# A change to a kernel

A Trainium2 kernel in raw Bass. Each change is traced through the code before it is run; then its result is given, and at the end why.

## The inputs

From the reference program:

~~~python
D_MODEL = 1024
BATCH = 1
SEQ = 128
DEPTH = 2
DEC_BATCH = 1
DEC_SEQ = 512
PAST_LEN = 128
GRID_W = 64
HEAD_DIM = 64
N_Q_HEADS = 8
N_KV_HEADS = 2
Q_PER_KV = N_Q_HEADS // N_KV_HEADS
ATTN_W = N_Q_HEADS * HEAD_DIM
KV_W = N_KV_HEADS * HEAD_DIM
WINDOW = 128
BLOCK = 128
ATTN_SCALE = 0.125
ROPE_THETA = 10000.0
NEG = -1e30
RWKV_HEADS = 4
RWKV_W = RWKV_HEADS * HEAD_DIM
DECAY_RANK = 64
ICLR_RANK = 64
GATE_RANK = 128
SHIFT_WIDTH = 3
DECAY_SCALE = 0.6065306597126334
GN_EPS = 64e-5
RWKV_IN_W = 3 * RWKV_W + GATE_RANK + 2 * DECAY_RANK + 2 * ICLR_RANK
RWKV_SPLITS = (RWKV_W, 2 * RWKV_W, 3 * RWKV_W, 3 * RWKV_W + GATE_RANK,
               3 * RWKV_W + GATE_RANK + 2 * DECAY_RANK)
FNET_GROUPS = 4
FNET_W = FNET_GROUPS * HEAD_DIM
MIX_W = ATTN_W + RWKV_W + FNET_W
IN_W = ATTN_W + 2 * KV_W + RWKV_IN_W + FNET_W
IN_SPLITS = (ATTN_W, ATTN_W + KV_W, ATTN_W + 2 * KV_W, ATTN_W + 2 * KV_W + RWKV_IN_W)
D_FF = -(-8 * D_MODEL // (3 * 256)) * 256
RMS_EPS = 1e-6
~~~

The reference program's inputs, by name, type and shape:

~~~text
x_prompt: float32 [1, 128, 1024]
x_sample: float32 [1, 512, 1024]
cache_k: float32 [1, 2, 128, 2, 64]
cache_v: float32 [1, 2, 128, 2, 64]
state_rwkv: float32 [1, 2, 2, 4, 64, 64]
c: float32 [1, 1024]
c_ctx: float32 [1024]
w_ada: float32 [2, 1024, 6144]
b_ada: float32 [2, 6144]
norm_mix_g: float32 [2, 1024]
norm_ffn_g: float32 [2, 1024]
w_in: float32 [2, 1024, 2176]
w_out: float32 [2, 1024, 1024]
attn_sink: float32 [2, 8]
rwkv_shift_w: float32 [2, 3, 1152]
rwkv_w0: float32 [2, 2, 256]
rwkv_w_up: float32 [2, 2, 64, 256]
rwkv_a0: float32 [2, 2, 256]
rwkv_a_up: float32 [2, 2, 64, 256]
rwkv_g_up: float32 [2, 128, 256]
rwkv_k_k: float32 [2, 256]
rwkv_k_a: float32 [2, 256]
rwkv_r_k: float32 [2, 4, 64]
rwkv_ln_g: float32 [2, 256]
rwkv_ln_b: float32 [2, 256]
ffn_w_in: float32 [2, 1024, 5632]
ffn_w_out: float32 [2, 2816, 1024]
norm_final_g: float32 [1024]
~~~

## The kernel

This version passes the check below. Parts that the changes do not touch are left out, as marked.

~~~python
import math
import numpy as np
import concourse.bass as bass
from concourse import mybir
from contextlib import ExitStack
D = 1024
NC_ = 128
NL = 512
T = NL + NC_
DEPTH = 2
KT = D // 128
DFF = 2816
# ... lines 13 to 17 left out
LCH = NL // CH
# ... lines 19 to 36 left out
def chunk_order():
    proj = [("rw", i) for i in range(5)] + [("q", 0), ("q", 1), ("k", 0), ("v", 0), ("fn", 0), ("fn", 1)]
    order = [(0, "ada", i) for i in range(4)]
    for l in range(DEPTH):
# ... lines 41 to 45 left out
        for now, then in zip(proj, proj[1:]):
            order.append((l,) + then)
# ... lines 48 to 69 left out
ADA_BLOCK = (0, 2, 1, 3) + tuple(range(4, 12))
NH = NL // 2
# ... lines 72 to 81 left out
UNITS = split_units()
# ... lines 83 to 113 left out
assert NITEM % 2 == 0 and len(ITEM_AT) == NITEM
# ... lines 115 to 138 left out
def chain_steps(group):
    per_chain = {}
    for p, ht, d, t in group:
        for hf in ((0, 1) if d == 0 else (1, 0)):
            per_chain.setdefault((ht, d), []).append((p, ht, d, t, hf, 2 * t + hf))
    return [step for steps in zip(*per_chain.values()) for step in steps]
# ... lines 145 to 155 left out
def state_plan():
    plan, n, cur = {}, 0, {}
    for g, group in enumerate(GROUPS):
        for p, ht, d, t in group:
            if g in (0, CTX_GROUP, 3):
                cur[(ht, d)] = (0, None)
        for (p, ht, d, t, hf, ck) in chain_steps(group):
            plan[(ht, g, d, ck)] = cur[(ht, d)]
            if needs_state(ck, d):
# ... lines 165 to 174 left out
class Signal:
# ... lines 176 to 180 left out
    def upto(self, l, n):
        assert l * self.per + n + self.primed > 0
# ... lines 183 to 194 left out
def build(nc, I, O):
# ... lines 196 to 200 left out
    MUL, ADD, SUB, MAX = ALU.mult, ALU.add, ALU.subtract, ALU.max
    ctx = ExitStack()
    with ctx:
        def sb(name, shape):
            return ctx.enter_context(nc.sbuf_tensor(name, shape, f32))
# ... lines 206 to 210 left out
        def sem(name):
            return ctx.enter_context(nc.semaphore(name))
        x = sb("x", [128, KT, T])
        ring = sb("ring", [128, SLOTS, SLOT_W])
        def over(name, shape, dt):
            with nc.sbuf_tensor(name, shape, dt) as t_:
# ... lines 217 to 224 left out
        masks = sb("masks", [128, 2, 128])
        lvl = sb("lvl", [128, 2, 6, 64])
        eye64 = sb("eye64", [128, 64])
# ... lines 228 to 245 left out
        end = sb("end", [128, 2, NCH])
# ... lines 247 to 259 left out
        with nc.sbuf_tensor("h", [128, KT, T], f32) as h, nc.sbuf_tensor("mix", [128, 25736], f32) as mix:
            pass
        def sbr(name, shape):
            return ctx.enter_context(nc.sbuf_tensor(name, shape, f32r))
        with ExitStack() as part:
            def sbp(name, shape):
                return part.enter_context(nc.sbuf_tensor(name, shape, f32r))
# ... lines 267 to 286 left out
        ident, swapm, onesD, ones64, mean64 = (mats[:, i, :] for i in range(5))
        def mixv(at, n):
            return mix[:, at:at + n]
        def rows(at, n):
            return mix[:, at:at + n * T].rearrange("p (a t) -> p a t", t=T)
        ush = rows(0, 9)
        qt = rows(5760, 4)
        kt = mixv(8320, T)
        vtok = mixv(8960, T)
        uf = rows(9600, 2)
        S2 = rows(S2_AT, 2)
        CC = rows(12160, 2)
        E0 = 13440
        raw = mix[:, E0:E0 + 1286].rearrange("p (a t) -> p a t", t=643)
        e01 = rows(E0, 2)
        KK = mixv(14726, T)
        rot = mixv(15366, T)
        PB = 16006
# ... lines 305 to 325 stand in the diff
        cx_table = mixv(24714, 256)
        chan_table, cos_table = dft_rows[:, 0:512], dft_rows[:, 512:512 + 2 * (NH + 1)]
        sin_table = dft_rows[:, 1026:1026 + 2 * (NH - 1)]
        turned_in = mix[:, 24200:24200 + 2 * NH].rearrange("p (a t) -> p a t", a=2)
        RAW_W = 516
        Pm = mix[:, PB:PB + 6 * RAW_W].rearrange("p (m g t) -> p m g t", m=3, g=2)
        PT = mix[:, PB + 6 * RAW_W:PB + 6 * RAW_W + 4096].rearrange("p (m c g t) -> p m c g t", m=4, c=4, g=2)
        dg = mix[:, PB + 6 * RAW_W + 4096:PB + 6 * RAW_W + 4608].rearrange("p (m g t) -> p m g t", m=2, g=2)
        inv_row = mixv(PB + 6 * RAW_W + 4608, 256).rearrange("p (m t) -> p m t", m=2)
        stout = ush[0:64, 7, 0:512].rearrange("p (h a t) -> p h a t", h=2, a=2)
        h1 = rows(S2_AT, 8)
        sq = ush[:, 4:6, :]
        a1 = ush[:, 7:9, :]
        row_of_out = (qt[:, 0, :], qt[:, 1, :], qt[:, 2, :], qt[:, 3, :],
                      ush[:, 2, :], ush[:, 3, :], uf[:, 0, :], uf[:, 1, :])
# ... lines 341 to 343 left out
        bonus_row = (ush[:, 0, :], BN1[:, :])
        row_of = ((h, 0, 2, 4, 6), (h1, 0, 2, 6, 4))
        xin = mix[:, 0:5 * D].rearrange("p (a t) -> p a t", a=5)
        crow = mix[0:16, 5 * D:5 * D + 128]
        xo = mix[:, 3840:3840 + 5 * D].rearrange("p (a t) -> p a t", a=5)
        grow = mix[:, 3840 + 5 * D:3840 + 6 * D]
        PS = ctx.enter_context(nc.psum_tensor("PS", [128, 8, 512], f32))
        ps = [PS[:, i, :] for i in range(8)]
# ... lines 352 to 408 left out
        prod_ps, lp_sb, diag_sb, t0_sb = (sig(x_, n2) for x_ in ("prod_ps", "lp_sb", "diag_sb", "t0_sb"))
# ... lines 410 to 453 left out
        def unit_weights(l, u):
            _, ck, g, nk = UNITS[u]
            n = CHUNK_AT[(l,) + ck]
# ... lines 457 to 474 left out
        def fast_slot(si, q):
            part = part_of(si)
            n = 7 * (si - FAST[part]) + q
            at = (n if part == 0 else n - 2) % 5
            if at < 3:
                both_ = [wsplit[:, 2048 - 1024 * at + 512 * i:2560 - 1024 * at + 512 * i].rearrange(
                    "p (k c) -> p k c", k=4) for i in range(2)]
            else:
                both_ = [(h_hi, h_lo)[at - 3][:, 0:4, TH + 128 * i:TH + 128 * i + 128] for i in range(2)]
# ... lines 484 to 492 left out
        def fast_in(q):
            first, second, left, right = slice(0, 4), slice(4, 8), slice(0, TH), slice(TH, T)
# ... lines 495 to 500 left out
        def params(e, l):
            e.wait_ge(par_ready.sem, par_ready.upto(l, 0))
            def prm(at, n, src):
                e.dma_start(prow[at:at + n, :], src.rearrange("(a p) -> a p", p=128)).then_inc(ld_prow[l], 16)
# ... lines 505 to 602 left out
        def _(e):
# ... lines 604 to 612 left out
            for l in range(DEPTH):
# ... lines 614 to 619 left out
                if l == 0:
                    e.dma_start(masks[:, :, :], I["t_masks"]).then_inc(ld_tab, 16)
                    e.dma_start(lvl[:, :, :, :], I["t_lvl"]).then_inc(ld_tab, 16)
# ... lines 623 to 642 left out
                for t in range(2):
                    nc.gpsimd.tensor_scalar(rate[t], ush[:, 2 + t, :], par[:, PR_KK + t:PR_KK + t + 1], None,
                                            MUL).then_inc(kk_raw(), 1)
                for t in range(2):
                    own.after(nc.gpsimd.tensor_tensor(bon[t], ush[:, t, :], ush[:, 2 + t, :], MUL))
# ... lines 648 to 650 left out
                    e.wait_ge(s0_ps.sem, s0_ps.upto(l, 2 * t))
                    for d in range(2):
                        for g in range(2):
                            e.dma_start(s0in[0:64, d, 64 * g:64 * g + 64],
                                        I["state_rwkv"][0, l, d, 2 * t + g]).then_inc(ld_state[t](16), 16)
                def by_r_and_rate(t):
                    e.wait_ge(exps_ready.sem, exps_ready.upto(l, t + 1))
                    taken(e, l, ("kinv", t))
                    rb = ush[:, t:t + 1, :].to_broadcast([128, 2, T])
                    kb = rate[t].unsqueeze(1).to_broadcast([128, 2, T])
                    H, A_, R_, K_, B_ = row_of[t]
                    nc.gpsimd.tensor_tensor(H[:, R_:R_ + 2, :], H[:, R_:R_ + 2, :], rb, MUL)
                    nc.gpsimd.tensor_tensor(H[:, A_:A_ + 2, :], H[:, A_:A_ + 2, :], kb, MUL).then_inc(ar_done(), 1)
                def unit_diagonals(g):
                    for n, (p, ht, d, t) in enumerate(GROUPS[g]):
                        e.wait_ge(lp_sb.sem, lp_sb.upto(l, 4 * g + n + 1))
                        nc.gpsimd.tensor_tensor(LP[p][:, :, BA, :], LP[p][:, :, BA, :],
                                                eye64[:, :].unsqueeze(1).to_broadcast([128, 2, 64]), ADD).then_inc(
                                                    diag_sb(), 1)
                state_in(0)
                by_r_and_rate(0)
                unit_diagonals(0)
                state_in(1)
                for g in range(1, 4):
                    unit_diagonals(g)
                e.wait_ge(fin_sb.sem, fin_sb.upto(l, 1))
                for t in range(2):
                    for d in range(2):
                        for g in range(2):
                            e.dma_start(O["new_s"][0, l, d, 2 * t + g],
                                        stout[:, t, d, 64 * g:64 * g + 64]).then_inc(fin_st(16), 16)
                unit_diagonals(4)
                def add_squares(la, which, k):
# ... lines 684 to 698 left out
        def _(e):
            mm = nc.tensor.matmul
            tr = nc.tensor.transpose
            e.wait_ge(ld_const, 16 * 3)
            tr(ps[6][:, 0:16], crow, ident[0:16, 0:16]).then_inc(xT_ps, 1)
            for t in range(5):
                e.wait_ge(ld_x[t], 16)
                for g in range(2):
# ... lines 707 to 709 left out
                    for k in range(4):
                        last = tr(ps[4 + n % 2][:, 128 * k:128 * k + 128],
                                  xin[:, t, 512 * g + 128 * k:512 * g + 128 * k + 128], ident)
# ... lines 713 to 719 left out
            def spread(lat, cx, v):
                for at, n, c in ((0, QW, 0), (QW, QW, 1), (2 * QW, QW, 2), (3 * QW, NL - 3 * QW, 3), (NL, NC_, 3)):
                    w = mats[:, 5 + c, :]
                    out = cx[:, at - NL:at - NL + n] if at >= NL else lat[:, at:at + n]
                    last = mm(out, w, v[:, at - QW * c:at - QW * c + n], start=True, stop=True)
                return last
            for l in range(DEPTH):
# ... lines 727 to 751 left out
                def last_part(k):
# ... lines 753 to 756 left out
                    if k in PAIR_ENDS or k >= KT - 2:
                        for at, c0, step in ((0, 0, 128), (128, NL, 0)):
                            for c in range(4):
                                last = mm(ps[5][32 * c:32 * c + 32, at:at + 128], onesD[:, 0:32],
                                          sq[:, k % 2, c0 + step * c:c0 + step * c + 128],
                                          start=(k == 1 and at == 0), stop=(k == KT - 1), skip_group_check=True)
# ... lines 763 to 765 left out
                    for t in range(5):
                        out = ps[4 + 2 * (k % 2)][:, 128 * t:128 * t + 128] if t < 4 else ps[7][:, 0:128]
                        last = tr(out, x[:, k, 128 * t:128 * t + 128], ident)
                    last.then_inc(xo_ps, 1)
                def warm(n):
                    for _ in range(n):
                        mm(ps[6][:, 0:256], ident, mats[:, 0:2, :], start=True, stop=True)
# ... lines 773 to 789 left out
                def ada_cols(j, la):
                    e.wait_ge(mrow_sb.sem, mrow_sb.upto(la, j + 1))
                    bank, at = (ps[4], 8 * ADA_BLOCK[j]) if j < 4 else (ps[5], 8 * j)
                    last = mm(bank[:, at:at + 8], mrow[:, :],
                              ident.rearrange("p (g s) -> p g s", g=4)[:, :, 0:2], start=True, stop=True)
                    last.then_inc(mcol_ps(), 1)
                def unit(u, order, total, first=0):
                    name, ck, g, nk = UNITS[u]
# ... lines 798 to 834 left out
                def product(si, q):
# ... lines 836 to 849 left out
                    for k in range(4):
                        for p in range(3):
                            last = mm(bank[:, 0:TH], (w_lo if p == 1 else w_hi)[:, k, :],
                                      (v_lo if p == 2 else v_hi)[:, k, :],
                                      start=(q in (A11, A12, S1_) and k == 0 and p == 0),
                                      stop=(k == 3 and p == 2), skip_group_check=True)
# ... lines 856 to 861 left out
                tr(lat[:, 0:NPR], prow[:, :], ident[0:NPR, 0:NPR]).then_inc(acc_ready(), 1)
# ... lines 863 to 917 left out
                for t in range(4):
                    tr(lat[:, 128 * t:128 * t + 128], KK[:, 128 * t:128 * t + 128], ident)
                tr(cx[:, 0:128], KK[:, NL:T], ident)
                tr(cx[:, 128:256], kt[:, NL:T], ident)
                e.wait_ge(ld_par.sem, ld_par.upto(l, ld_par.per))
                tr(cx[:, 256:384], ckv[:, 0, :], ident).then_inc(acc_ready(), 1)
                whole(UNIT_OF[("fn", 1)])
                def lora_rows(kind, t):
                    which, src = {"w": (0, 7), "a": (1, 8)}[kind]
                    for d in range(2):
                        lat, cx = begin((kind, t, d))
                        both(lat, cx, lora[64 * d:64 * d + 64, which, 128 * t:128 * t + 128], 0, 1,
                             ush[64 * d:64 * d + 64, src, :]).then_inc(acc_ready(), 1)
# ... lines 931 to 990 left out
                def attention(first, last_pair, items_before):
                    for q_ in range(2):
                        e.wait_ge(acc_free[q_].sem, acc_free[q_].upto(l, (items_before + 1 - q_) // 2))
                    def scores(m):
# ... lines 995 to 997 left out
                        at = 0
                        for kind, t, nt in key_runs(b):
                            w = 128 * nt
                            for g in range(2):
                                r = slice(64 * g, 64 * g + 64)
                                src = kcT[r, :] if kind == "cache" else kt[r, 128 * t:128 * t + w]
                                last = mm(ps[2 * (m % 2) + g][:, at:at + w], qt[r, j, 128 * b:128 * b + 128], src,
                                          start=True, stop=True)
                            at += w
                        last.then_inc(s_ps(), 1)
                    def transposes(m):
                        b, j = ATT[m]
                        for g in range(2):
# ... lines 1011 to 1014 left out
                            for c in range(len(key_tiles(b))):
                                last = tr(ps[4 + g][:, 128 * c:128 * c + 128], Pm[:, m % 3, g, 1 + 128 * c:129 + 128 * c],
                                          ident)
                            last.then_inc(pt_ps(), 1)
                    def values(m):
# ... lines 1020 to 1024 left out
                        tiles = key_tiles(b)
                        for c, (kind, t) in enumerate(tiles):
                            for g in range(2):
                                v = (ckv[:, 1, 64 * g:64 * g + 64] if kind == "cache"
                                     else vtok[:, 128 * t + 64 * g:128 * t + 64 * g + 64])
                                mm(bank[64 * g:64 * g + 64, 0:128], v, PT[:, m % 4, c, g, :],
                                   start=(c == 0), stop=(c == len(tiles) - 1))
# ... lines 1032 to 1046 left out
                attention(0, NATT_A, ITEM_AT[("out", 0)])
                nchain = [0]
                rows_of = (slice(0, 64), slice(64, 128))
                def state_in(ht):
                    e.wait_ge(ld_state[ht].sem, ld_state[ht].upto(l, 64))
                    for d in range(2):
                        tr(ps[7][:, 64 * d:64 * d + 64], s0in[0:64, d, :], ident[0:64, 0:64]).then_inc(s0_ps(), 1)
                def recurrence(first, last_group, items_before, pairs_before):
                    for q_ in range(2):
                        e.wait_ge(acc_free[q_].sem, acc_free[q_].upto(l, (items_before + 1 - q_) // 2))
                    e.wait_ge(o_sb.sem, o_sb.upto(l, pairs_before))
                    halves = [(hd, ck, rows_of[ck], rows_of[1 - ck]) for hd in range(2) for ck in range(2)]
                    def products(g, n):
# ... lines 1060 to 1073 stand in the diff
                        p, ht, d, t = GROUPS[g][n]
                        H, A_, R_, K_, B_ = row_of[ht]
                        if g in (0, 3) and p == 3:
                            e.wait_ge(s0_sb.sem, s0_sb.upto(l, 2 * ht + 2))
                        if g == 3 and p == 3:
                            e.wait_ge(fin_sb.sem, fin_sb.upto(l, 1))
                        c = slice(128 * t, 128 * t + 128)
# ... lines 1081 to 1087 stand in the diff
                        e.wait_ge(t0_sb.sem, t0_sb.upto(l, 4 * g + n + 1))
# ... lines 1089 to 1096 stand in the diff
                        group = GROUPS[g]
                        ng = len(group)
                        base = ng * g
                        for ht in sorted({q[1] for q in group}):
                            e.wait_ge(scaled_ready.sem, scaled_ready.upto(l, ht + 1))
                            e.wait_ge(ar_done.sem, ar_done.upto(l, ht + 1))
                        if g > first:
                            e.wait_ge(st_sb.sem, st_sb.upto(l, nchain[0]))
                            e.wait_ge(y_sb.sem, y_sb.upto(l, base))
                        if g == 3:
                            for ht in range(2):
                                for d in range(2):
                                    last = tr(ps[6][0:64, 256 * ht + 128 * d:256 * ht + 128 * d + 128],
                                              St[ht][:, d, 0, :], ident)
# ... lines 1111 to 1114 left out
                            token_tiles(g, n)
                        for n in range(ahead_, 2):
                            products(g, n)
                        ahead_ = 0
                        products(g, 2)
                        first_inverse(g, 0)
                        products(g, 3)
                        for n in range(1, ng):
                            first_inverse(g, n)
                        gx = 6 * base
                        for lv in range(1, 6):
                            at = 5 * base + (lv - 1) * ng
                            for n, (p, ht, d, t) in enumerate(group):
                                e.wait_ge(xy_sb.sem, xy_sb.upto(l, gx + (lv - 1) * ng + n + 1))
                                for hd, ck, cs, os in halves:
                                    if lv == 5:
                                        mm(ps[2 * p][cs, 128 + 64 * hd:192 + 64 * hd], LP[p][cs, hd, KA, :],
                                           TOK[p][cs, tV, 64 * hd:64 * hd + 64], start=True, stop=True)
                                    last = mm(ps[2 * p + 1][cs, 128 + 64 * hd:192 + 64 * hd], LP[p][os, hd, BA, :],
                                              XY[p][os, 2 + hd, :], start=True, stop=True)
                                last.then_inc(p1_ps(), 1)
                            for n, (p, ht, d, t) in enumerate(group):
                                e.wait_ge(p1_sb.sem, p1_sb.upto(l, at + n + 1))
                                for hd, ck, cs, os in halves:
                                    if lv < 5:
                                        mm(ps[2 * p + 1][os, 64 * hd:64 * hd + 64], XY[p][cs, hd, :], P1[p][cs, hd, :],
                                           start=True, stop=True)
                                    last = mm(ps[2 * p][cs, 64 * hd:64 * hd + 64], P1[p][cs, hd, :], XY[p][cs, hd, :],
                                              start=True, stop=True)
# ... lines 1144 to 1169 stand in the diff
                        for i, (p, ht, d, t, hf, ck) in enumerate(chain_steps(group)):
                            n = [q[0] for q in group].index(p)
                            e.wait_ge(qmn_sb.sem, qmn_sb.upto(l, base + n + 1))
                            slot, need = PLAN[(ht, g, d, ck)]
                            if need is None and g == CTX_GROUP:
                                e.wait_ge(ctx_zero.sem, ctx_zero.upto(l, 1))
                            elif need is None:
                                e.wait_ge(s0_sb.sem, s0_sb.upto(l, 2 * ht + d + 1))
                            else:
                                e.wait_ge(st_sb.sem, st_sb.upto(l, need))
                            if needs_state(ck, d):
                                for o in rows_of:
                                    last = mm(ps[2 * p + 1 - hf][o, 256:320], MN[o, p, 0, hf, :], St[ht][o, d, slot, :],
                                              start=False, stop=True, skip_group_check=True)
                                last.then_inc(st_ps(), 1)
                                nchain[0] += 1
                            for o in rows_of:
                                last = mm(ps[2 * p + hf][o, 192:256], St[ht][o, d, slot, :], Qt[p][o, hf, :],
                                          start=False, stop=True, skip_group_check=True)
# ... lines 1189 to 1191 left out
                            if g in (0, 3) and i in (4, 5):
                                n = i - 4
                                assert GROUPS[g + 1][n][0] == order[n][0]
# ... lines 1195 to 1213 left out
                for t in range(2):
                    lat, cx = post_begin(("mean", t))
                    both(lat, cx, mean64, 0, 1, ush[:, 2 + t, :]).then_inc(post_ready(), 1)
# ... lines 1217 to 1228 left out
                for t in range(2):
                    lat, cx = post_begin(("g", t))
                    both(lat, cx, lora[:, 2, 128 * t:128 * t + 128], 0, 1, ush[:, 6, :]).then_inc(post_ready(), 1)
# ... lines 1232 to 1281 left out
        def _(e):
# ... lines 1283 to 1288 left out
            for n in range(10):
                t, g = n // 2, n % 2
                e.wait_ge(xT_ps, n + 2)
                c = slice(128 * t, 128 * t + 128)
# ... lines 1293 to 1313 left out
            for l in range(DEPTH):
# ... lines 1315 to 1351 left out
                for m in range(9):
# ... lines 1353 to 1360 left out
                    act(ush[:, m, 0:TH], lat[:, 0:TH], ACT.Copy, scale=w1)
                    act(ush[:, m, TH:T], cx[:, 0:TH], ACT.Copy, scale=w1).then_inc(free(), 1)
# ... lines 1363 to 1394 left out
                act(ush[:, 6, :], ush[:, 6, :], ACT.Sigmoid)
                act(ush[:, 7, :], ush[:, 7, :], ACT.Tanh).then_inc(lora_in(), 1)
                fcopy(1)
                def lora_sigmoid(kind, t):
                    for d in range(2):
                        free, lat, cx = ready((kind, t, d))
                        at = (PR_W0 if kind == "w" else PR_A0) + 2 * d + t
                        bias = par[:, at:at + 1]
# ... lines 1403 to 1488 left out
                def recurrence(first, last_group):
                    for g in range(first, last_group):
# ... lines 1491 to 1497 left out
                        for d in range(2) if g in (0, 3) else ():
                            ht = group[0][1]
                            e.wait_ge(s0_ps.sem, s0_ps.upto(l, 2 * ht + 2))
                            ck = 0 if d == 0 else LCH - 1
                            act(St[ht][:, d, 0, :], ps[7][:, 64 * d:64 * d + 64], ACT.Copy,
                                scale=emid[:, ht, d, ck:ck + 1]).then_inc(s0_sb(), 1)
                        def tokens(n):
                            p = group[n][0]
                            e.wait_ge(tok_ps.sem, tok_ps.upto(l, base + n + 1))
                            act(TOK[p].rearrange("p (b a) t -> p b (a t)", b=2), PS[:, 2 * p:2 * p + 2, 256:512],
                                ACT.Copy).then_inc(tok_sb(), 1)
                        def inverse_copy(lv, n):
                            p = group[n][0]
                            e.wait_ge(xy_ps.sem, xy_ps.upto(l, 6 * base + lv * ng + n + 1))
                            src = ps[2 * p][:, 0:256] if lv == 5 else PS[:, 2 * p:2 * p + 2, 0:128]
                            dst = XY[p].rearrange("p a t -> p (a t)") if lv == 5 else XY[p].rearrange(
                                "p (b a) t -> p b (a t)", b=2)
                            act(dst, src, ACT.Copy).then_inc(xy_sb(), 1)
                        for n in range(ng):
                            tokens(n)
                        if g == 3:
                            row_split(ROW_EARLY[0])
                            row_split(ROW_EARLY[1])
                        if g == 4:
                            e.wait_ge(ft_done.sem, ft_done.upto(l, 2))
                            row_split(ROW_EARLY[4])
                            row_split(ROW_EARLY[5])
                        for lv in range(6):
                            for n in range(ng):
# ... lines 1527 to 1533 stand in the diff
                            row_split(ROW_EARLY[3])
                            weight_high(NPROJ)
                recurrence(0, CTX_GROUP)
                attention(NATT_A, NATT, None)
                e.wait_ge(o_sb.sem, o_sb.upto(l, NATT))
                load_root_table()
                recurrence(CTX_GROUP, len(GROUPS))
                e.wait_ge(y_ps.sem, y_ps.upto(l, NPAIR))
                weight_high(NPROJ + 1)
                for t in range(2):
                    post_taken(e, l, ("mean", t))
                    act(e01[:, t, :], ush[:, 2 + t, :], ACT.Square).then_inc(ysq_ready(), 1)
# ... lines 1546 to 1606 left out
                def block_ahead(si, q, step):
                    n = 7 * si + q + step
# ... lines 1609 to 1683 left out
        def _(e):
# ... lines 1685 to 1693 left out
            V.tensor_tensor(eye64[:, :], ident[:, 0:64], ident[:, 64:128], ADD)
            def gains(l, which, part=0):
                k = slice(0, KT) if which else slice(4 * part, 4 * part + 4)
                n = 24 * which + 8
                g = par[:, (PR_NMIX, PR_NFFN)[which]:(PR_NMIX, PR_NFFN)[which] + 8][:, k].unsqueeze(2).to_broadcast(
# ... lines 1699 to 1702 left out
            def mod_half(l, part):
                e.wait_ge(mcol_ps.sem, mcol_ps.upto(l, 2 * part + 2))
                for at in (4 * part, 8 + 4 * part):
                    own.after(V.tensor_tensor(mod[:, at:at + 4, :],
                                              ps[4][:, 2 * at:2 * at + 8].rearrange("p (m s) -> p m s", s=2),
                                              par[:, PR_ADA + at:PR_ADA + at + 4].unsqueeze(2).to_broadcast([128, 4, 2]),
# ... lines 1709 to 1713 left out
            def norm_scale(l, which, tiles, low=True):
# ... lines 1715 to 1719 left out
                for k in tiles:
# ... lines 1721 to 1724 left out
                if tiles[-1] == KT - 1:
# ... lines 1726 to 1728 left out
                if low:
                    for k in tiles:
# ... lines 1731 to 1739 left out
            for l in range(DEPTH):
# ... lines 1741 to 1769 left out
                for m in range(9):
# ... lines 1771 to 1774 left out
                    V.scalar_tensor_tensor(ush[:, m, 0:NL], r_[:, 0:512], wl, ush[:, m, 0:NL], MUL, ADD)
                    own.after(V.scalar_tensor_tensor(ush[:, m, NL:T], r_[:, 513:641], wl, ush[:, m, NL:T], MUL, ADD))
                    V.scalar_tensor_tensor(ush[:, m, 0:NL], r_[:, 2:514], wr, ush[:, m, 0:NL], MUL, ADD)
                    V.scalar_tensor_tensor(ush[:, m, NL:T], r_[:, 515:643], wr, ush[:, m, NL:T], MUL,
# ... lines 1779 to 1792 left out
                def prep(t, step):
# ... lines 1794 to 1796 left out
                    H, A_, R_, K_, B_ = row_of[t]
                    a_, k_ = (h[:, 6:8, :], CC) if t == 0 else (a1, h1[:, 6:8, :])
                    if step == "forward":
# ... lines 1800 to 1802 left out
                    elif step == "backward":
                        own.after(V.tensor_tensor_scan(CC[:, 1, :], reset[:, :], S2[:, 1, :], 0.0, MUL, ADD))
                    elif step == 1:
                        V.tensor_copy(end[:, 0, :].unsqueeze(2), c0[:, :, 63:64])
                        V.tensor_copy(mid[:, 0, :].unsqueeze(2), c0[:, :, 31:32])
                        own.after(V.tensor_copy(end[:, 1, :].unsqueeze(2), c1[:, :, 63:64]))
                        own.after(V.tensor_tensor(CC[:, 1, :], S2[:, 1, :], CC[:, 1, :], SUB))
                    elif step == 2:
                        own.after(V.tensor_tensor(c1, c1, end[:, 1, :].unsqueeze(2).to_broadcast([128, NCH, CH]), ADD))
                        own.after(V.tensor_copy(mid[:, 1, :].unsqueeze(2), c1[:, :, 32:33]))
                    elif step == 3:
                        own.after(V.tensor_tensor(chunks(CC), chunks(CC),
                                                  mid[:, :, :].rearrange("p a c -> p (a c)").unsqueeze(2).to_broadcast(
                                                      [128, 2 * NCH, CH]), SUB))
                    elif step == 4:
                        own.after(V.tensor_tensor(end[:, :, :], end[:, :, :], mid[:, :, :], SUB))
                        V.tensor_tensor(S2, CC, S2, SUB).then_inc(cum_ready(), 1)
                    elif step == 5:
# ... lines 1821 to 1826 left out
                    elif step == 6:
                        own.after(V.tensor_scalar(k_, a_, par[:, PR_KA + t:PR_KA + t + 1], omka[:, t:t + 1], MUL, ADD))
                    elif step == 7:
                        own.after(V.tensor_tensor(k_, k_, ush[:, 2 + t:3 + t, :].to_broadcast([128, 2, T]), MUL))
                    elif step == 8:
                        own.after(V.tensor_tensor(a_, a_, H[:, 4:6, :], MUL))
                    elif step == 9:
                        own.after(V.tensor_tensor(H[:, K_:K_ + 2, :], H[:, 4:6, :], k_, MUL))
                    elif step == 10:
                        last = V.scalar_tensor_tensor(H[:, B_:B_ + 2, :], a_, -1.0,
                                                      rate[t].unsqueeze(1).to_broadcast([128, 2, T]), MUL, MUL)
                        last.then_inc(scaled_ready(), 1)
                        e.wait_ge(scaled_ready.sem, scaled_ready.upto(l, t + 1))
                    elif step == 11:
                        own.after(V.tensor_tensor(H[:, R_:R_ + 2, :], H[:, R_:R_ + 2, :],
                                                  ush[:, t:t + 1, :].to_broadcast([128, 2, T]), MUL))
                    elif step == 12:
                        V.tensor_tensor(H[:, A_:A_ + 2, :], H[:, A_:A_ + 2, :],
                                        rate[t].unsqueeze(1).to_broadcast([128, 2, T]), MUL).then_inc(ar_done(), 1)
# ... lines 1846 to 1852 left out
                def bonus(t):
# ... lines 1854 to 1856 left out
                    own.after(V.tensor_tensor(bonus_row[t], bon[t], ush[:, 4 + t, :], MUL))
                for step in ("forward", "backward", 1, 2, 3, 4):
                    prep(0, step)
# ... lines 1860 to 1865 left out
                for step in range(5, 11):
                    prep(0, step)
                def attention(first, last_pair, between):
                    def softmax_in(m):
# ... lines 1870 to 1875 left out
                        V.tensor_copy(Pm[:, m % 3, :, 0:1], nsink[:, j:8:4].unsqueeze(2))
# ... lines 1877 to 1880 left out
                    def inverse(m):
# ... lines 1882 to 1886 left out
                        V.tensor_tensor(dg[:, m % 2, :, :], ident.unsqueeze(1).to_broadcast([128, 2, 128]),
                                        den[:, b % 2, j, :].unsqueeze(2).to_broadcast([128, 2, 128]),
# ... lines 1889 to 1897 left out
                    for m in range(first, last_pair + 3):
# ... lines 1899 to 1904 left out
                        if m - first in between:
                            kind, step = between[m - first]
                            kind(step)
# ... lines 1908 to 1911 left out
                own.after(V.tensor_tensor(mod[:, 16:48, :], ps[5][:, 32:96].rearrange("p (m s) -> p m s", s=2),
                                          par[:, PR_ADA + 16:PR_ADA + 48].unsqueeze(2).to_broadcast([128, 32, 2]), ADD))
                gains(l, 1)
                def second(step):
                    prep(1, step)
# ... lines 1917 to 1925 left out
                    own.after(V.tensor_tensor(G5[:, 0:NH - 1], even, odd, SUB))
                    own.after(V.tensor_tensor(even, even, odd, ADD))
                    V.tensor_copy(odd, G5[:, NH - 2::-1]).then_inc(ft_done(), 1)
                    e.wait_ge(ft_done.sem, ft_done.upto(l, f + 1))
                nchain = [0]
                def recurrence(first, last_group):
                    for g in range(first, last_group):
                        group = GROUPS[g]
                        ng = len(group)
                        base = ng * g
                        if g == 0:
                            prep(1, 5)
                            prep(1, 6)
                        def factors(n):
                            p, ht, d, t = group[n]
                            e.wait_ge(prod_ps.sem, prod_ps.upto(l, base + n + 1))
                            V.tensor_tensor(LP[p].rearrange("p h (a b) t -> p h a (b t)", a=2),
                                            PS[:, 2 * p:2 * p + 2, 0:256].rearrange("p h (a t) -> p h a t", a=2),
                                            masks[:, d, :].unsqueeze(1).unsqueeze(1).to_broadcast([128, 2, 2, 128]),
                                            MUL).then_inc(lp_sb(), 1)
                        def first_level(n):
                            p, ht, d, t = group[n]
                            e.wait_ge(diag_sb.sem, diag_sb.upto(l, base + n + 1))
                            V.tensor_tensor(T0[p], LP[p][:, :, BA, :], lvl[:, d, 0:1, :].to_broadcast([128, 2, 64]),
                                            MUL).then_inc(t0_sb(), 1)
                        factors(0)
                        for n in range(1, ng):
                            factors(n)
                            first_level(n - 1)
                        first_level(ng - 1)
                        if g == CTX_GROUP:
                            mirror(0)
                        if g < CTX_GROUP:
                            prep(1, 7 + 2 * g)
                        elif g == 3:
                            row_lower(ROW_EARLY[0])
                        elif g == 4:
                            row_lower(ROW_EARLY[2])
                        for lv in range(1, 6):
                            at = 5 * base + (lv - 1) * ng
                            for n, (p, ht, d, t) in enumerate(group):
                                e.wait_ge(p1_ps.sem, p1_ps.upto(l, at + n + 1))
                                V.tensor_tensor(P1[p], ps[2 * p + 1][:, 128:256].rearrange("p (a t) -> p a t", a=2),
                                                lvl[:, d, lv:lv + 1, :].to_broadcast([128, 2, 64]), MUL).then_inc(
# ... lines 1970 to 1979 left out
                        for n, (p, ht, d, t) in enumerate(group):
                            e.wait_ge(qmn_ps.sem, qmn_ps.upto(l, base + n + 1))
                            c = slice(128 * t, 128 * t + 128)
                            two = PS[:, 2 * p:2 * p + 2, :]
                            V.tensor_tensor(MN[:, p, 0, :, :], two[:, :, 0:64],
                                            eye64[:, :].unsqueeze(1).to_broadcast([128, 2, 64]), ADD)
                            V.tensor_tensor(Qt[p], two[:, :, 64:128],
                                            row_of[ht][0][:, 2 + d, c].rearrange("p (c t) -> p c t", c=2), ADD)
                            V.tensor_tensor(MN[:, p, 1, :, :], two[:, :, 128:192],
                                            dec[:, ht, d, 2 * t:2 * t + 2].unsqueeze(2).to_broadcast([128, 2, 64]),
# ... lines 1990 to 1993 left out
                        for i, (p, ht, d, t, hf, ck) in enumerate(steps):
                            if needs_state(ck, d):
                                slot, need = PLAN[(ht, g, d, ck)]
                                e.wait_ge(st_ps.sem, st_ps.upto(l, nchain[0] + 1))
                                e.wait_ge(qmn_sb.sem, qmn_sb.upto(l, base + len(group)))
                                V.scalar_tensor_tensor(St[ht][:, d, 1 - slot, :], ps[2 * p + 1 - hf][:, 256:320],
                                                       dec[:, ht, d, ck:ck + 1], MN[:, p, 1, hf, :], MUL,
# ... lines 2001 to 2007 left out
                            c = slice(128 * t, 128 * t + 128)
                            yc = ush[:, 2 + ht, c].rearrange("p (c t) -> p c t", c=2)
                            yp = PS[:, 2 * p:2 * p + 2, 192:256]
# ... lines 2011 to 2029 left out
                for t in range(2):
                    free, lat, cx = post(("mean", t))
                    y = ush[:, 2 + t, :]
                    V.tensor_tensor(y[:, 0:NL], y[:, 0:NL], lat[:, :], SUB)
                    V.tensor_tensor(y[:, NL:T], y[:, NL:T], cx[:, 0:NC_], SUB).then_inc(free(), 1)
                for t in range(2):
                    y = ush[:, 2 + t, :]
                    post_taken(e, l, ("var", t))
                    V.reciprocal(e01[:, t, 0:QW], e01[:, t, 0:QW]).then_inc(var_inv(), 1)
                for t in range(2):
                    y = ush[:, 2 + t, :]
# ... lines 2041 to 2047 left out
                for t in range(2):
                    y = ush[:, 2 + t, :]
# ... lines 2050 to 2054 left out
                def turned(k):
                    e.wait_ge(ld_grow, 16)
                    e.wait_ge(xo_ps, k + 1)
                    c = slice(128 * k, 128 * k + 128)
                    V.tensor_tensor(xo[:, 0:4, c], ps[4 + 2 * (k % 2)][:, :].rearrange("p (a t) -> p a t", a=4),
                                    grow[:, c].unsqueeze(1).to_broadcast([128, 4, 128]), MUL)
                    V.tensor_tensor(xo[:, 4, c], ps[7][:, 0:128], grow[:, c], MUL).then_inc(xo_sb, 1)
                def residual(name, m, gate_at, split):
                    free, lat, cx = ready(name)
                    for a, b, bank, at in ((0, split, lat, 0), (split, NL, cx, 0), (NL, T, cx, NL - split)):
                        if a < b:
                            s = 1 if a == NL else 0
                            last = V.scalar_tensor_tensor(x[:, m, a:b], bank[:, at:at + b - a],
# ... lines 2068 to 2120 left out
                def low_ahead(si, q, step=4):
                    n = 7 * si + q + step
# ... lines 2123 to 2192 left out
        assert not bad, bad
# ... lines 2194 to 2199 left out
def tables():
# ... lines 2201 to 2236 left out
    for g in range(2):
        o = slice(HD * g, HD * g + HD)
# ... lines 2239 to 2245 left out
    q, at = np.arange(1, NH + 1), np.arange(NH + 1)
    a = 2 * np.pi * (np.outer(q, at) % NL) / NL
# ... lines 2248 to 2274 left out
~~~

## The check

Each version is built for the chip and then run in the instruction-level simulator with its race detector on. The run must end, and the outputs must be finite and agree with the reference within bounds. A version can fail by a data race, a semaphore race, a deadlock, NaN or inf, wrong values, a read of memory that it has not written, or a refusal by the build. The simulator fills memory that was never written with NaN and refuses most reads of bytes that still belong to an earlier tile. The race detector takes semaphore waits and drains, with what follows from them, as order. Queue order serves between TensorE's matmuls and transposes, except in the row-tile case below; on another engine it does not order a compute instruction's write after an earlier compute instruction's read, whatever the distance. It also counts as data races, when nothing orders them, two engines on one PSUM bank and 32-partition quadrant, reads included; two matmuls from different row tiles of one tiling mode into one bank and quadrant; and two Pool instructions in which different Q7 cores both read or both write the same 16 partitions, the cores being counted from each operand's start partition. A wait on an engine's compute instruction covers its earlier compute instructions. Most reads of SBUF or PSUM bytes last written under another tensor's name are refused, padding included.

## Change 1, to the kernel above

~~~diff
--- before.py
+++ after.py
@@ -305,21 +305,22 @@
         PW = 2272
         pb = [PB + PW * p for p in range(4)]
         KK1 = mixv(25736 - T, T)
-        assert pb[3] + 1920 <= 25736 - T
+        assert pb[3] + 2048 <= 25736 - T
         TOK = [mix[:, b:b + 512].rearrange("p (a t) -> p a t", a=4) for b in pb]
         XY = [mix[:, b + 512:b + 768].rearrange("p (a t) -> p a t", a=4) for b in pb]
         LP = [mix[:, b + 768:b + 1280].rearrange("p (h a t) -> p h a t", h=2, a=4) for b in pb]
         P1 = [mix[:, b + 1280:b + 1408].rearrange("p (a t) -> p a t", a=2) for b in pb]
         T0 = [mix[:, b + 1408:b + 1536].rearrange("p (a t) -> p a t", a=2) for b in pb]
-        UG = [mix[:, b + 1536:b + 1792].rearrange("p (h a t) -> p h a t", h=2, a=2) for b in pb]
-        Qt = [mix[:, b + 1792:b + 1920].rearrange("p (c t) -> p c t", c=2) for b in pb]
-        tA, tK, tB, tV = range(4)
-        KA, KR, BA, BR = range(4)
+        GV = [mix[:, b + 1536:b + 1920].rearrange("p (a h t) -> p a h t", a=3, h=2) for b in pb]
+        Qt = [mix[:, b + 1920:b + 2048].rearrange("p (c t) -> p c t", c=2) for b in pb]
+        tA, tKB, tV = 0, 1, 3
+        KA, BA, KBR = 0, 2, (1, 3)
         def a_and_w1(p, r, hd):
             at = pb[p] + 64 * hd
             return mix[r, at:at + 1280].rearrange("p (a t) -> p a t", t=640)[:, :, 0:64]
-        def b_and_br(p, r, hd):
-            at, step = pb[p] + 256 + 64 * hd, 704 + 192 * hd
+        def b_and_br(p, r, hd, ck):
+            at = pb[p] + 128 * (tKB + ck) + 64 * hd
+            step = pb[p] + 768 + 256 * hd + 64 * KBR[ck] - at
             return mix[r, at:at + 2 * step].rearrange("p (a t) -> p a t", t=step)[:, :, 0:64]
         rope = mix[:, PB:PB + 1024].rearrange("p (a t) -> p a t", a=2)
         Z = mix[:, PB:PB + 1536].rearrange("p (a t) -> p a t", a=3)
@@ -1060,14 +1061,15 @@
                         p, ht, d, t = GROUPS[g][n]
                         H, A_, R_, K_, B_ = row_of[ht]
                         e.wait_ge(tok_sb.sem, tok_sb.upto(l, 4 * g + n + 1))
-                        tiles = [(hd, rows_of[hd], rows_of[ck], rows_of[1 - ck],
+                        tiles = [(hd, ck, rows_of[hd], rows_of[ck], rows_of[1 - ck],
                                   slice(128 * t + 64 * ck, 128 * t + 64 * ck + 64)) for ck in range(2) for hd in range(2)]
-                        for hd, hs, cs, os, c in tiles:
-                            mm(ps[2 * p + hd][os, 128:192], H[hs, B_ + d, c], H[hs, A_ + d, c], start=True, stop=True)
-                        for hd, hs, cs, os, c in tiles:
-                            mm(ps[2 * p + hd][cs, 0:128], H[hs, K_ + d, c], H[hs, d:d + 3:2, c], start=True, stop=True)
-                        for hd, hs, cs, os, c in tiles:
-                            last = mm(ps[2 * p + hd][cs, 192:256], H[hs, B_ + d, c], H[hs, R_ + d, c],
+                        for hd, ck, hs, cs, os, c in tiles:
+                            out = ps[2 * p + hd][os, 0:256].rearrange("p (a t) -> p a t", a=4)
+                            mm(out[:, 2:4, :] if ck else out[:, 2:0:-1, :], H[hs, B_ + d, c], H[hs, d:d + 3:2, c],
+                               start=True, stop=True)
+                        for hd, ck, hs, cs, os, c in tiles:
+                            out = ps[2 * p + hd][cs, 0:256].rearrange("p (a t) -> p a t", a=4)
+                            last = mm(out[:, 0:2 + 2 * ck:1 + 2 * ck, :], H[hs, K_ + d, c], H[hs, d:d + 3:2, c],
                                       start=True, stop=True)
                         last.then_inc(prod_ps(), 1)
                     def token_tiles(g, n):
@@ -1081,7 +1083,9 @@
                         b0, b1 = ps[2 * p], ps[2 * p + 1]
                         tr(b0[:, 256:384], H[:, A_ + d, c], ident)
                         tr(b0[:, 384:512], H[:, K_ + d, c], ident)
-                        tr(b1[:, 256:384], H[:, B_ + d, c], ident)
+                        mm(b0[64:128, 384:512], H[:, B_ + d, 128 * t:128 * t + 64], ident, start=True, stop=True)
+                        tr(b1[:, 256:384], H[:, K_ + d, c], ident)
+                        tr(b1[0:64, 256:384], H[:, B_ + d, 128 * t + 64:128 * t + 128], ident)
                         tr(b1[:, 384:512], ush[:, 4 + ht, c], ident).then_inc(tok_ps(), 1)
                     def first_inverse(g, n):
                         p = GROUPS[g][n][0]
@@ -1089,8 +1093,9 @@
                         for hd, ck, cs, os in halves:
                             mm(ps[2 * p + 1][os, 64 * hd:64 * hd + 64], T0[p][os, hd, :], eye64[os, :],
                                start=True, stop=True)
-                            last = mm(ps[2 * p][cs, 64 * hd:64 * hd + 64], eye64[os, :], T0[p][os, hd, :],
-                                      start=True, stop=True)
+                        for ck in range(2):
+                            last = mm(ps[2 * p][rows_of[ck], 0:128], ident[:, 64 - 64 * ck:128 - 64 * ck],
+                                      T0[p].rearrange("p h t -> p (h t)"), start=True, stop=True)
                         last.then_inc(xy_ps(), 1)
                     ahead_ = 0
                     for g in range(first, last_group):
@@ -1144,26 +1149,25 @@
                                 last.then_inc(xy_ps(), 1)
                         for n, (p, ht, d, t) in enumerate(group):
                             e.wait_ge(xy_sb.sem, xy_sb.upto(l, gx + 5 * ng + n + 1))
+                            for ck in range(2):
+                                tr(ps[2 * p][:, 128 + 128 * ck:256 + 128 * ck], ush[:, 4 + ht, 128 * t:128 * t + 128], ident)
                             for hd, ck, cs, os in halves:
-                                last = mm(ps[2 * p][cs, 128 * hd:128 * hd + 128], XY[p][cs, hd, :],
+                                out = ps[2 * p][os, 0:384].rearrange("p (a h t) -> p a h t", a=3, h=2)
+                                last = mm(out[:, 0:2 + ck:1 + ck, hd, :], XY[p][cs, hd, :],
                                           a_and_w1(p, cs, hd), start=True, stop=True)
                             last.then_inc(ug_ps(), 1)
                         for n, (p, ht, d, t) in enumerate(group):
                             e.wait_ge(ug_sb.sem, ug_sb.upto(l, base + n + 1))
-                            quads = [(rows_of[hd], hd, ps[2 * p + ck], rows_of[ck], slice(64 * hd, 64 * hd + 64))
+                            quads = [(rows_of[hd], hd, ck, ps[2 * p + ck], rows_of[1 - ck], slice(64 * hd, 64 * hd + 64))
                                      for hd in range(2) for ck in range(2)]
-                            for o, hd, b, r, ho in quads:
-                                mm(b[o, 0:128], UG[p][r, hd, 0, :], b_and_br(p, r, hd), start=True, stop=True)
-                            for o, hd, b, r, ho in quads:
-                                mm(b[o, 128:192], TOK[p][r, tK, ho], TOK[p][r, tV, ho], start=True, stop=False)
-                            for o, hd, b, r, ho in quads:
-                                mm(b[o, 128:192], TOK[p][r, tB, ho], UG[p][r, hd, 1, :], start=False, stop=True)
-                            for o, hd, b, r, ho in quads:
-                                mm(b[o, 192:256], TOK[p][r, tV, ho], LP[p][r, hd, KR, :], start=True, stop=False,
-                                   skip_group_check=True)
-                            for o, hd, b, r, ho in quads:
-                                last = mm(b[o, 192:256], UG[p][r, hd, 1, :], LP[p][r, hd, BR, :], start=False,
-                                          stop=False, skip_group_check=True)
+                            for o, hd, ck, b, os, ho in quads:
+                                mm(b[o, 0:128], GV[p][os, 0, hd, :], b_and_br(p, os, hd, ck), start=True, stop=True)
+                            for o, hd, ck, b, os, ho in quads:
+                                mm(b[o, 128:192], TOK[p][:, tKB + ck, ho], GV[p][:, 1 + ck, hd, :],
+                                   start=True, stop=True)
+                            for o, hd, ck, b, os, ho in quads:
+                                last = mm(b[o, 192:256], GV[p][:, 1 + ck, hd, :], LP[p][:, hd, KBR[ck], :],
+                                          start=True, stop=False, skip_group_check=True)
                             last.then_inc(qmn_ps(), 1)
                         seen = {}
                         order = y_order(group)
@@ -1527,7 +1531,7 @@
                                 inverse_copy(lv, n)
                         for n, (p, ht, d, t) in enumerate(group):
                             e.wait_ge(ug_ps.sem, ug_ps.upto(l, base + n + 1))
-                            act(UG[p].rearrange("p h a t -> p (h a t)"), ps[2 * p][:, 0:256],
+                            act(GV[p].rearrange("p a h t -> p (a h t)"), ps[2 * p][:, 0:384],
                                 ACT.Copy).then_inc(ug_sb(), 1)
                         if g == 3:
                             row_split(ROW_EARLY[2])
~~~

### Trace

1. The diff, hunk by hunk.
 - Layout: `UG` becomes `GV` (three 128-column slots at b+1536), `Qt` moves to b+1920, the slot names become `tKB`, `KBR`, and `b_and_br` takes `ck`.
 - `products`: twelve matmuls become eight, in banks 2p+hd, columns 0:256.
 - `token_tiles`: K goes to both slots 1 and 2, with half of each overwritten by B.
 - `first_inverse`: the `ps[2 * p]` half becomes two K=128 matmuls against `ident`.
 - `ug` stage: two transposes of `ush[:, 4 + ht, ...]` into columns 128:384, and the products now land on rows `os`.
 - `qmn` stage: K=128 matmuls replace accumulated pairs.
 - ACT: the copy to `GV` is 384 columns wide. No semaphore count changes.

2. Layout. PB=16006 and PW=2272, so pb[3]=22822. The end is 22822+2048=24870, and 25736-640=25096, so the assert holds. Tiles do not meet, since 2048<2272. Does the moved `Qt` hit `cx_table` at 24714..24970? `Qt` of p=3 is 24742..24870, inside it; the old `Qt`, 24614..24742, already wrote its first 28 columns in the same instruction slot. The table's reads had to be ordered before that write and its reload after. The loads themselves are left out, but the same instruction touches the same table. Attention's buffers span PB..PB+8060 and already cover the earlier tiles.

3. `products`, d=0, h rows A=0, R=2, K=4, B=6. `H[hs, d:d+3:2, c]` is rows 0 and 2, that is A and R, shape [64,2,64].
 - ck=0, B matmul: output rows 64:128, `2:0:-1` gives slots 2 then 1, so BA goes to slot 2 and BR to slot 1.
 - ck=1, B matmul: rows 0:64, slots 2 and 3.
 - K matmul: ck=0 rows 0:64 slots 0,1; ck=1 rows 64:128, `0:4:3`, slots 0,3.
 Rows 0:64 therefore get slots 0,1 from K and 2,3 from B; rows 64:128 get 0,3 from K and 2,1 from B. All 256 columns are written once. Slot `KBR[ck]` holds KR on `cs` and BR on `os`. The mask multiplies slots 0,2 with one half and 1,3 with the other, so A-type and R-type products keep their masks. BA stays at slot 2, which `unit_diagonals` and `first_level` use. Each bank 2p+hd sees only row tile hd. The negative output step is a signed element step; the kernel already slices with `-1` for Vector operands.

4. `token_tiles`. Slot 1 is K, then rows 64:128 become B tokens of chunk 0 through `H[:, B_ + d, 128 * t:128 * t + 64]` (lhsT [128,64]) against `ident`: output [64,128], the transpose. Slot 2 is K, with rows 0:64 becoming B tokens of chunk 1. Slot 3 is V. So slot `tKB+ck` has K on `cs`, B on `os`. Are the overwrites ordered? All are TensorE instructions with 128 contraction rows starting at row 0, so queue order serves. An M=64, K=128 matmul at partition 64 occurs in `values` (`bank[64 * g:...]`, g=1), and a [128,64] transpose onto rows 0:64 occurs with `St`. Both operand forms are legal.

5. `first_inverse`. For ck=0 the stationary is `ident[:, 64:128]`, so output rows 0:64 equal T0 rows 64:128, which is `os`, at columns 64*hd+t. For ck=1 it is `ident[:, 0:64]`. The old value is reproduced. All of `T0` is written by `first_level`, and `t0_sb` is awaited, so zero times unwritten memory cannot arise. Bank 2p receives this; bank 2p+1 receives the 64-row matmuls, row tile `os` into `os`.

6. `ug`. The wait on `xy_sb` at gx+5*ng+n+1 puts ACT's level-5 read of `ps[2 * p][:, 0:256]` before the transposes. Columns 256:384 held tokens, already copied before `tok_sb`. Both transposes place V[token, 64*hd+v] in slots 1 and 2. Then ck=0 writes rows 64:128, slots `0:2:1` = 0,1; ck=1 writes rows 0:64, slots `0:3:2` = 0,2. Slot 0 is G on `os`; slot 1+ck has V on `cs` and U on `os`. `a_and_w1` still reads A at pb+64hd and XY slot 2+hd at +640.

7. Does the overwrite race across row tiles? The transposes use the full 128-row tile, the products 64-row tiles at rows 0 and 64. Among the 64-row products, quadrants 0,1 get only row tile 64 and quadrants 2,3 only row tile 0. The stated conflict is between different row tiles of one tiling mode; a full-height tile overlaps every row group and is another mode. Each product uses `start=True`; the Trainium skill's PSUM page says such a matmul overwrites its elements, so U replaces V without adding. ACT reads all 384 columns, all written, after `ug_ps`.

8. `ush[:, 4 + ht]` is read later than before. Its known next writer is through `sq = ush[:, 4:6, :]`, whose squares come past the recurrence's `y_ps` signals; those TensorE signals cover earlier reads. `bonus` only reads it. The exact lines of the squares are left out.

9. `b_and_br`, hd=1, ck=0: at=pb+192, step=768+256+64-192=896, so the second block is pb+1088, which is LP[hd=1] slot 1. For ck=1, hd=0: at=pb+256, step=704, second block pb+960, slot 3. Partitions are `os`, where B and BR lie. G on `os` contracts with them as before.

10. `qmn`. Bank 2p+ck gets the 64-row matmuls only from row tile 1-ck, after `ug_sb`. N is K·V on `cs` plus B·U on `os`, one 128-row contraction; y is V·KR plus U·BR, likewise. The last start in each bank and quadrant is the y matmul, so its columns 192:256 have set bits and the chain's `start=False` adds. Columns 256:320 have clear bits, since every bank and both halves saw `start=True`, so the state product overwrites, although bank 2p's columns were V or U a moment earlier. Chain matmuls use row tile o, but wait on `qmn_sb` first.

11. Reuse over groups. The next `GV` copy waits on the next `ug_ps`, issued after the previous `qmn` reads on TensorE. The next `tok_ps` covers the reads of `TOK` the same way, and `Qt` is written after `qmn_ps`.

12. Forecast: algebra, coverage and waits close. The riskiest new access is the 64-row product overwriting V in `ps[2 * p][os, 128:384]`, closed by queue order with a full-height tile and by `start=True`. What remains is the unseen use of the columns around b+1920 and the builder's view of the reversed output. A pass is the likeliest result.

Verdict before the run: it passes the check (chance of passing: 79 in 100).

### Result

The version passed the check. It also gave the right result on a Trainium2 chip.

## Why change 1 passed

A near version was refused by the build:

~~~text
AssertionError: matmul: the stationary operand (lhsT) lowers to [[5120, 128], [1280, 2], [1, 64]], which must be a [K, M] pattern with exactly one free dimension (got 3 dims including the partition dim); slice or rearrange lhsT so its free dims merge (the compiler back end: "RHS AP can only have one free dimension")
  line 699, in build: @block.tensor
  line 1206, in _: recurrence(0, CTX_GROUP, ITEM_AT[("out", 0)], NATT_A)
  line 1120, in recurrence: token_tiles(g, n)
  line 1088, in token_tiles: tr(out, H[:, first_:then + step // 2:step, cc], ident)
~~~

From that version to this one (the hunks that bear on the fault; 8 others are left out):

~~~diff
--- before.py
+++ after.py
@@ -1083,8 +1083,8 @@
                         b0, b1 = ps[2 * p], ps[2 * p + 1]
                         tr(b0[:, 256:384], H[:, A_ + d, c], ident)
-                        for first_, then, out, cc in ((K_ + d, B_ + d, b0[:, 384:512], slice(128 * t, 128 * t + 64)),
-                                                      (B_ + d, K_ + d, b1[:, 256:384], slice(128 * t + 64, 128 * t + 128))):
-                            step = then - first_
-                            tr(out, H[:, first_:then + step // 2:step, cc], ident)
+                        tr(b0[:, 384:512], H[:, K_ + d, c], ident)
+                        mm(b0[64:128, 384:512], H[:, B_ + d, 128 * t:128 * t + 64], ident, start=True, stop=True)
+                        tr(b1[:, 256:384], H[:, K_ + d, c], ident)
+                        tr(b1[0:64, 256:384], H[:, B_ + d, 128 * t + 64:128 * t + 128], ident)
                         tr(b1[:, 384:512], ush[:, 4 + ht, c], ident).then_inc(tok_ps(), 1)
                     def first_inverse(g, n):
~~~

The place where this could most easily have broken is the mixed K/B token tile in `token_tiles`. The near version built it with one transpose whose stationary operand took two rows of `H`: `H[:, first_:then + step // 2:step, cc]`. The message gives its lowering as `[[5120, 128], [1280, 2], [1, 64]]`. The two 64-column runs lie 1280 elements apart and cannot merge, so there are two free dims. The deciding rule, from the message, is that lhsT needs exactly one.

The passing lines load only contiguous columns of one row. K is transposed whole through `H[:, K_ + d, c]`, then half is overwritten with B through `H[:, B_ + d, 128 * t:128 * t + 64]` into rows 64:128, or through the second 64 columns into rows 0:64. Each lhsT has one free dim. The other new stationaries, such as `GV[p][:, 1 + ck, hd, :]`, `TOK[p][:, tKB + ck, ho]` and `ident[:, 64 - 64 * ck:128 - 64 * ck]`, do too. The stepped patterns stand only in the moving operand or the output.

The overwrites are right because these TensorE instructions span all 128 contraction rows, so queue order serves. In the `mm`, `start=True` replaces K; the half written by `tr` shows no flag, and the pass bears it out. The eight other hunks between the versions are not printed; the message does not blame them.

The trace in hindsight. Step 4 decided it: it found the two half-overwrites ordered and their operands legal, though by likeness to `values` and `St`, without the one-free-dim rule.

Step 2 is false in the span "PB..PB+8060": `inv_row`, the last of the printed attention buffers, ends at PB + 6*516+4608+256 = PB + 7960, column 23966. That still covers `Qt` of p=0 to 2, which ends at 22598, but not p=3's moved `Qt` at 24742. The 28-column overlap of the old `Qt` with `cx_table` is counted correctly; the step does not say that `GV` of p=3, 24358..24742, now writes those 28 columns, from ACT.

Steps 2 and 8 rested on left-out lines: the loads and reads of `cx_table`, and the squares written into `sq`. The pass settles both doubts for this version, as well as the reversed output `out[:, 2:0:-1, :]` left open in steps 3 and 12.

To carry over. When a matmul or transpose is merged to gather several blocks, lower its stationary operand to steps and counts and check that exactly one free dim remains; here the passing moving operand and output carried a two-block stride where the stationary operand was refused.
